# A change to a kernel

A Trainium2 kernel in Tile. Each change is traced through the code before it is run; then its result is given, and at the end why.

## The inputs

From the reference program:

~~~python
D_MODEL = 1024
BATCH = 1
SEQ = 512
DEPTH = 1
CHUNK = 64
Q_BLOCK = 128
D_FF = 2816
FFN_RES_WEIGHT = 0.5
ADA_SUBLAYERS = 3
ADA_WIDTH = ADA_SUBLAYERS * 3 * D_MODEL
MLA_HEADS = 8
MLA_Q_RANK = 256
MLA_KV_RANK = 128
MLA_NOPE = 64
MLA_ROPE = 32
MLA_V = 64
ROPE_THETA = 10000.0
CA_HEADS = 8
CA_HEAD_DIM = 64
CA_LEFT_CHUNKS = 8
CA_BAND = CA_LEFT_CHUNKS + 1
MAX_REL_DIST = 256
CA_WIDTH = CA_HEADS * CA_HEAD_DIM
MLA_OUT_WIDTH = MLA_HEADS * MLA_V
W_IN_COLS = MLA_Q_RANK + MLA_KV_RANK + MLA_ROPE + 3 * CA_WIDTH + 2 * D_MODEL
EPS = 1e-6
NEG_INF = -1e30
kernel_name = "hybrid_mla_chunkattn_macaron_adaln"
_drawn_inputs = setup_inputs
def setup_inputs(seed: int = 0) -> dict:
    key = jax.random.key(seed)
    ks = jax.random.split(key, 24)
    L, D = DEPTH, D_MODEL
    def w(k, shape, fan_in, mult=1.0):
        return jax.random.normal(k, shape, jnp.float32) * (mult * fan_in ** -0.5)
    def gain(k, shape):
        return 1.0 + 0.1 * jax.random.normal(k, shape, jnp.float32)
    offsets = jax.random.randint(ks[2], (BATCH, 1), 0, 64, dtype=jnp.int32) * CHUNK
    positions = offsets + jnp.arange(SEQ, dtype=jnp.int32)[None, :]
    return {
        "x": jax.random.normal(ks[0], (BATCH, SEQ, D), jnp.float32),
        "c": jax.random.normal(ks[1], (BATCH, D), jnp.float32),
        "positions": positions,
        "w_ada": w(ks[3], (L, D, ADA_WIDTH), D),
        "b_ada": 0.1 * jax.random.normal(ks[4], (L, ADA_WIDTH), jnp.float32),
        "ffn1_norm": gain(ks[5], (L, D)),
        "ffn1_w_in": w(ks[6], (L, D, 2 * D_FF), D),
        "ffn1_w_out": w(ks[7], (L, D_FF, D), D_FF),
        "mix_norm": gain(ks[8], (L, D)),
        "w_in": w(ks[9], (L, D, W_IN_COLS), D),
        "mla_q_norm": gain(ks[10], (L, MLA_Q_RANK)),
        "mla_w_uq": w(ks[11], (L, MLA_Q_RANK, MLA_HEADS * (MLA_NOPE + MLA_ROPE)), MLA_Q_RANK),
        "mla_kv_norm": gain(ks[12], (L, MLA_KV_RANK)),
        "mla_w_ukv": w(ks[13], (L, MLA_KV_RANK, MLA_HEADS * (MLA_NOPE + MLA_V)), MLA_KV_RANK),
        "rel_bias": 0.5 * jax.random.normal(ks[14], (L, 2 * MAX_REL_DIST + 1, CA_HEADS), jnp.float32),
        "w_branch_a": w(ks[15], (L, MLA_OUT_WIDTH, D), MLA_OUT_WIDTH),
        "w_branch_b": w(ks[16], (L, CA_WIDTH, D), CA_WIDTH),
        "w_out": w(ks[17], (L, D, D), D),
        "ffn2_norm": gain(ks[18], (L, D)),
        "ffn2_w_in": w(ks[19], (L, D, 2 * D_FF), D),
        "ffn2_w_out": w(ks[20], (L, D_FF, D), D_FF),
        "final_norm": gain(ks[21], (D,)),
    }
def setup_inputs(seed=0):
    import zlib
    import numpy as np
    out = dict(_drawn_inputs(seed))
    spreads = {}
    factors = {'mix_norm': 2.803, 'mla_q_norm': 8.0, 'mla_kv_norm': 3.27}
    for name, (base, spread) in spreads.items():
        noise = np.random.default_rng([zlib.crc32(name.encode()), seed]).standard_normal(out[name].shape)
        drawn = base * np.exp(spread * noise) if base else spread * noise
        out[name] = __import__('jax').numpy.asarray(drawn.astype(out[name].dtype))
    for name, factor in factors.items():
        out[name] = (out[name] * factor).astype(out[name].dtype)
    return out
~~~

## The kernel

This version passes the check below. Parts that the changes do not touch are left out, as marked.

~~~python
import math
from contextlib import ExitStack
import numpy as np
import concourse.bass as bass
import concourse.tile as tile
from concourse import mybir
from concourse.masks import make_identity
F32 = mybir.dt.float32
F32R = mybir.dt.float32r
I32 = mybir.dt.int32
AF = mybir.ActivationFunctionType
ALU = mybir.AluOpType
AX = mybir.AxisListType
PSUM = bass.MemoryType.PSUM
P = 128
S = 512
D = 1024
NT = S // P
KT = D // P
FF = 2816
NF = FF // P
F0 = 3
HEADS = 8
NOPE, ROPE = 64, 32
QD = NOPE + ROPE
HROPE = ROPE // 2
LAT = 256 + 128 + 32
EPS = 1e-6
BIG = 1e30
MLA_SCALE = QD ** -0.5
CA_SCALE = 64 ** -0.5
COL_FFN1, COL_MIX, COL_FFN2, COL_Q, COL_KV, COL_C = 0, 8, 16, 24, 26, 27
NCOL = 35
def split_bits(value, bits, parts):
    out = []
    for _ in range(parts - 1):
        _, e = math.frexp(value)
        q = 2.0 ** (e - bits)
        piece = math.floor(value / q) * q
        out.append(piece)
        value -= piece
    out.append(float(np.float32(value)))
    return out
class Block:
    def __init__(self, tc, io, ctx):
        self.tc, self.nc, self.io = tc, tc.nc, io
        nc = self.nc
        self.fix = ctx.enter_context(tc.tile_pool(name="fix", bufs=1))
        self.ring = ctx.enter_context(tc.tile_pool(name="ring", bufs=3))
        self.ps = ctx.enter_context(tc.tile_pool(name="ps", bufs=2, space=PSUM))
        fix = self.fix
        self.x = fix.tile([P, NT, D], F32, tag="x16", name="x_sb")
        dram = ctx.enter_context(tc.tile_pool(name="dram", bufs=1, space=bass.MemoryType.DRAM))
        self.x_home = [dram.tile([P, D], F32, name=f"x_home{t}") for t in range(NT)]
        self.hH = fix.tile([P, KT, S], F32R, name="h_hi")
        self.hL = fix.tile([P, KT, S], F32R, name="h_lo")
        self.ident = fix.tile([P, P], F32, name="ident")
        self.ones = fix.tile([P, P], F32R, name="ones")
        self.cols = fix.tile([P, NCOL], F32, name="cols_sb")
        self.cact = fix.tile([P, KT], F32, name="cact")
        self.neghalf = fix.tile([P, 4], F32, name="neghalf")
        self.scale = [fix.tile([P, KT], F32, name=f"scale{i}") for i in range(3)]
        self.shift = [fix.tile([P, KT], F32, name=f"shift{i}") for i in range(3)]
        self.cos = fix.tile([P, NT, HROPE], F32, name="cos_sb")
        self.sin = fix.tile([P, NT, HROPE], F32, name="sin_sb")
        self.ss = fix.tile([P, NT, 2], F32, name="ss")
        self.rstd = fix.tile([P, NT], F32, name="rstd")
        make_identity(nc, self.ident)
        nc.gpsimd.memset(self.ones.bitcast(F32), 1.0)
        nc.gpsimd.memset(self.neghalf, -0.5)
    def bank(self, tag):
        return self.ps.tile([P, 512], F32, tag=tag, name="ps_" + tag, bufs={"mm": 3, "o": 1}.get(tag, 2))
    def sc4(self, shape=(P, D), dtype=F32):
        return self.ring.tile(list(shape), dtype, tag="sc4", name="sc4")
    def raw(self, n, src):
        t = self.ring.tile([P, n], F32, tag="raw", name="raw", bufs=4)
        self.nc.sync.dma_start(t, src)
        return t
    def split(self, src, hi, lo, low_engine=None):
        nc = self.nc
        nc.scalar.copy(hi, src)
        (low_engine or nc.vector).tensor_tensor(lo, src, hi.bitcast(F32), op=ALU.subtract)
    def unit(self, n, src, low_engine=None):
        raw = self.raw(n, src)
        hi = self.ring.tile([P, n], F32R, tag="wh", name="wh")
        lo = self.ring.tile([P, n], F32R, tag="wl", name="wl")
        self.split(raw, hi, lo, low_engine or self.low_engine)
        return hi, lo
    def mm3(self, ps, lhs, rhs, start, stop):
        (lh, ll), (rh, rl) = lhs, rhs
        mm = self.nc.tensor.matmul
        mm(ps, lh, rh, start=start, stop=False)
        mm(ps, lh, rl, start=False, stop=False)
        mm(ps, ll, rh, start=False, stop=stop)
    def rsqrt(self, out, mean):
        nc = self.nc
        n = mean.shape[-1]
        nc.gpsimd.tensor_tensor(out, mean, self.neghalf[:, :n], op=ALU.pow)
    def square_half(self, t, hf, junk):
        self.nc.scalar.activation(
            junk, self.x[:, t, hf * 512:(hf + 1) * 512], AF.Square,
            scale=1.0 / 32.0, accum_out=self.ss[:, t, hf:hf + 1])
    def token_rstd(self, t):
        nc = self.nc
        nc.vector.tensor_scalar(self.ss[:, t, 0:1], self.ss[:, t, 0:1], EPS, None, op0=ALU.add)
        nc.vector.tensor_tensor(self.ss[:, t, 0:1], self.ss[:, t, 0:1], self.ss[:, t, 1:2], op=ALU.add)
        self.rsqrt(self.rstd[:, t:t + 1], self.ss[:, t, 0:1])
    def norm_token(self, t, which, xn):
# ... lines 109 to 122 left out
        ts = slice(t * P, (t + 1) * P)
        self.split(h32, self.hH[:, :, ts], self.hL[:, :, ts])
    def ada_init(self, acc, n, src):
        self.nc.gpsimd.memset(acc[:, :n], 0.0)
        self.nc.scalar.dma_start(acc[0:1, :n], src)
    def ada_step(self, acc, j, w):
        self.nc.vector.scalar_tensor_tensor(acc, w, self.cact[:, j:j + 1], acc, op0=ALU.mult, op1=ALU.add)
    def ada_columns(self, acc, n, tag="t"):
        nc = self.nc
        res = self.ring.tile([P, KT], F32, tag="adac", name="adac", bufs=2)
        for g in range(0, n, 4):
            m = min(4, n - g)
            pt = self.bank(tag)
            for j in range(m):
                nc.tensor.transpose(pt[:, j * P:(j + 1) * P], acc[:, (g + j) * P:(g + j + 1) * P], self.ident)
            nc.vector.tensor_reduce(
                res[:, g:g + m], pt[:, :m * P].rearrange("p (j c) -> p j c", j=m), axis=AX.X, op=ALU.add)
        return res
    def ada_rows(self, acc, out):
        nc = self.nc
        hi, lo = self.sc4(dtype=F32R), self.sc4(dtype=F32R)
        self.split(acc, hi, lo)
        for hf in range(2):
            cs = slice(hf * 512, (hf + 1) * 512)
            ps = self.bank("t")
            nc.tensor.matmul(ps, self.ones, hi[:, cs], start=True, stop=False)
            nc.tensor.matmul(ps, self.ones, lo[:, cs], start=False, stop=True)
            nc.scalar.mul(out[:, cs], ps, 0.5)
    def ada_vector(self, pool, vec):
        io = self.io
        acc = pool.tile([P, D], F32, tag="ada", name="ada_acc")
# ... lines 154 to 157 left out
        layer, kind = divmod(vec, 3)
        if kind == 2:
            self.gate[layer] = self.fix.tile([P, D], F32, tag="gate", name="gate_bc", bufs=2)
# ... lines 161 to 168 left out
    def vectors(self, pool, vecs):
        for vec in vecs:
            yield from self.ada_vector(pool, vec)
    @staticmethod
    def advance(gen, n):
        for _ in range(n):
            next(gen, None)
    def set_scale(self, layer, ks, res):
        col = (COL_FFN1, COL_MIX, COL_FFN2)[layer]
        self.nc.vector.scalar_tensor_tensor(
            self.scale[layer][:, ks], res, 1.0, self.cols[:, col + ks.start:col + ks.stop],
            op0=ALU.add, op1=ALU.mult)
    def rope_angles(self):
        nc, io = self.nc, self.io
        n = NT * HROPE
        work = self.sc4((P, 4, n))
        pos_i = self.ring.tile([P, NT], I32, tag="posi", name="pos_i", bufs=1)
# ... lines 186 to 203 left out
        sin = self.sin.rearrange("p t f -> p (t f)")
        cos = self.cos.rearrange("p t f -> p (t f)")
        nc.scalar.activation(sin, ang, AF.Sin)
        nc.scalar.activation(q, ang, AF.Sin, scale=0.5)
        nc.vector.tensor_tensor(q, q, q, op=ALU.mult)
        nc.vector.tensor_scalar(cos, q, -2.0, 1.0, op0=ALU.mult, op1=ALU.add)
    def start(self, pool):
        nc, io = self.nc, self.io
        nc.scalar.dma_start(self.cols, io["cols"])
        xns = []
        for t in range(NT):
            nc.sync.dma_start(self.x[:, t], io["x"][t * P:(t + 1) * P])
            xn = pool.tile([P, D], F32, tag="act", name="xn0", bufs=NF)
# ... lines 217 to 223 left out
        for k in range(KT):
            acc = pool.tile([P, D], F32, tag="act", name="ada0", bufs=NF)
# ... lines 226 to 244 left out
    def swiglu(self, pool, psg, psu):
        nc = self.nc
        sc = self.sc4((P, 2, S))
        nc.scalar.activation(sc[:, 0], psg, AF.Silu)
        nc.vector.tensor_tensor(sc[:, 1], sc[:, 0], psu, op=ALU.mult)
        act = pool.tile([P, 2, S], F32R, tag="act", name="act", bufs=NF)
        self.split(sc[:, 1], act[:, 0], act[:, 1])
        return act
    def ffn_up(self, pool, w1, fs, side, early=0):
        jobs = [(f, gu) for f in fs for gu in range(2)]
        ps, units, acts = {}, {}, []
        def mms(job, ns):
            hi, lo = units[job]
            for k in range(KT):
                cs = slice(k * P, (k + 1) * P)
                self.mm3(ps[job][:, ns], (hi[:, cs], lo[:, cs]), (self.hH[:, k, ns], self.hL[:, k, ns]),
                         k == 0, k == KT - 1)
# ... lines 262 to 277 left out
        return acts
    def down(self, lhs, nk, w2, gate, tail, after):
        nc = self.nc
        nu = nk // 2
        def mms(u, unit, t, ps):
            hi, lo = unit
            for j in range(2):
                k = 2 * u + j
                cs = slice(j * 512, (j + 1) * 512)
                self.mm3(ps[t], lhs(k, t), (hi[:, cs], lo[:, cs]), k == 0, k == nk - 1)
        for hf in range(2):
            cs = slice(hf * 512, (hf + 1) * 512)
            ps = [self.bank(tag) for tag in (("mm", "mm", "mm", "o") if hf else ("s", "s", "t", "t"))]
            held = []
            for u in range(nu):
                unit = self.unit(D, w2[hf][:, 2 * u:2 * u + 2])
                if u < nu - tail:
                    for t in range(NT):
                        mms(u, unit, t, ps)
                else:
                    held.append((u, unit))
            for t in range(NT):
                for u, unit in held:
                    mms(u, unit, t, ps)
                y32 = self.sc4()
                y = y32[:, cs]
                nc.vector.tensor_tensor(y, ps[t], gate[:, cs], op=ALU.mult)
                nc.vector.tensor_tensor(self.x[:, t, cs], self.x[:, t, cs], y, op=ALU.add)
                self.square_half(t, hf, y)
                if hf:
                    self.token_rstd(t)
                    after(t, y32)
    def v_parts(self, mp, v, h):
        nc = self.nc
        vs = mp.tile([P, NT, P], F32R, tag="vs", name="vs", bufs=2)
        o = (h % 2) * 64
        src = v[:, :, h * 64:(h + 1) * 64]
        hi, lo = vs[:, :, o:o + 64], vs[:, :, 64 - o:128 - o]
        nc.scalar.copy(hi, src)
        nc.gpsimd.tensor_tensor(lo, src, hi.bitcast(F32), op=ALU.subtract)
        return vs
    def attend(self, mp, h, scores, mask, v, out):
        nc = self.nc
        probs = self.sc4((P, 10 * P))
        st = mp.tile([P, 16], F32, tag="stat", name="stat", bufs=3)
        offs = []
        for qi in range(NT):
            n = (qi + 1) * P
            o = P * (qi * (qi + 1) // 2)
            offs.append(o)
            s = self.bank("s")
            scores(s, qi, n)
            p = probs[:, o:o + n]
            low, tot, inv = (st[:, 4 * qi + i:4 * qi + i + 1] for i in range(3))
            nc.vector.tensor_tensor_reduce(
                p, s[:, :n], mask[:, (NT - 1 - qi) * P:], 1.0, 3.0e38, ALU.add, ALU.min, low)
            nc.scalar.activation(p, p, AF.Exp, scale=-1.0, bias=low, accum_out=tot)
            nc.vector.reciprocal(inv, tot)
            nc.vector.tensor_scalar(p, p, inv, None, op0=ALU.mult)
        vs = self.v_parts(mp, v, h)
        o = self.bank("o")
        for kb in range(NT):
            n = (NT - kb) * P
            pt = self.bank("t")
            for i, qi in enumerate(range(kb, NT)):
                nc.tensor.transpose(
                    pt[:, i * P:(i + 1) * P], probs[:, offs[qi] + kb * P:offs[qi] + (kb + 1) * P], self.ident)
            ph = mp.tile([P, 512], F32R, tag="pt_hi", name="pt_hi", bufs=2)
            pl = mp.tile([P, 512], F32R, tag="pt_lo", name="pt_lo", bufs=2)
            nc.scalar.copy(ph[:, :n], pt[:, :n])
            nc.vector.tensor_tensor(pl[:, :n], pt[:, :n], ph[:, :n].bitcast(F32), op=ALU.subtract)
            nc.tensor.matmul(o[:, kb * P:], vs[:, kb], ph[:, :n], start=kb == 0, stop=False)
            nc.tensor.matmul(o[:, kb * P:], vs[:, kb], pl[:, :n], start=False, stop=kb == NT - 1)
        if h % 2 == 0:
            self.o32 = mp.tile([P, 512], F32, tag="o32", name="o32", bufs=2)
        b = (h % 2) * 64
        main, rest = slice(b, b + 64), slice(64 - b, 128 - b)
        nc.scalar.copy(self.o32[main], o[rest])
        nc.vector.tensor_tensor(self.o32[main], o[main], self.o32[main], op=ALU.add)
        if h % 2:
            self.split(self.o32, out[0][:, h // 2], out[1][:, h // 2])
    def project(self, ps, src):
        hi, lo = self.unit(D, src)
        for k in range(KT):
            cs = slice(k * P, (k + 1) * P)
            self.mm3(ps, (hi[:, cs], lo[:, cs]), (self.hH[:, k], self.hL[:, k]), k == 0, k == KT - 1)
    def latents(self, mp, t, wlat, lat_hi, lat_lo, kpe):
        nc = self.nc
        ts = slice(t * P, (t + 1) * P)
        ps = self.bank("s")
        for k in range(KT):
            self.mm3(ps[:, :LAT], (self.hH[:, k, ts], self.hL[:, k, ts]), (wlat[k // 4][0][:, k % 4], wlat[k // 4][1][:, k % 4]),
                     k == 0, k == KT - 1)
        st = mp.tile([P, 16], F32, tag="stat", name="stat", bufs=3)
        lat = self.sc4((P, 2, 384))
        nc.scalar.activation(lat[:, 0, :256], ps[:, :256], AF.Square, scale=1.0 / 16.0, accum_out=st[:, 0:1])
        nc.scalar.activation(lat[:, 0, 256:], ps[:, 256:384], AF.Square, accum_out=st[:, 1:2])
        nc.vector.tensor_scalar(st[:, 1:2], st[:, 1:2], 1.0 / 128.0, None, op0=ALU.mult)
        nc.vector.tensor_scalar(st[:, 0:2], st[:, 0:2], EPS, None, op0=ALU.add)
        self.rsqrt(st[:, 2:4], st[:, 0:2])
        nc.vector.tensor_scalar(lat[:, 0, :256], ps[:, :256], st[:, 2:3], None, op0=ALU.mult)
        nc.vector.tensor_scalar(lat[:, 0, 256:], ps[:, 256:384], st[:, 3:4], None, op0=ALU.mult)
        nc.scalar.copy(kpe[:, t], ps[:, 384:LAT])
        pt = self.bank("mm")
        for j in range(3):
            js = slice(j * P, (j + 1) * P)
            nc.tensor.transpose(pt[:, js], lat[:, 0, js], self.ident)
            nc.scalar.mul(lat[:, 1, js], pt[:, js], self.cols[:, COL_Q + j:COL_Q + j + 1])
        self.split(lat[:, 1].rearrange("p (j c) -> p j c", j=3), lat_hi[:, :, ts], lat_lo[:, :, ts])
    def rotate(self, mp, v, cos, sin, shape):
        x1, x2 = v
        rot = mp.tile([P, 4] + shape, F32, tag="rot", name="rot", bufs=1)
        a, b, c, d = (rot[:, i] for i in range(4))
        tt = self.nc.gpsimd.tensor_tensor
        tt(a, x1, cos, op=ALU.mult)
        tt(b, x2, sin, op=ALU.mult)
        tt(c, x1, sin, op=ALU.mult)
        tt(d, x2, cos, op=ALU.mult)
        tt(x1, a, b, op=ALU.subtract)
        tt(x2, c, d, op=ALU.add)
    def x6(self, shape, dtype, name):
        return self.mp.tile(shape, dtype, tag="x6", name=name, bufs=4)
    def x8(self, shape, dtype, name):
        return self.mp.tile(shape, dtype, tag="x8", name=name, bufs=5)
    def mla_inputs(self, wlat):
        nc, io, mp = self.nc, self.io, self.mp
        lat_hi, lat_lo = (self.x6([P, 3, S], F32R, "lat_" + p) for p in "hl")
        kpe = mp.tile([P, NT, ROPE], F32, name="kpe")
        for t in range(NT):
            nc.scalar.dma_start(self.x_home[t], self.x[:, t])
            self.latents(mp, t, wlat, lat_hi, lat_lo, kpe)
        for t in range(NT):
            self.rotate(mp, (kpe[:, t, :HROPE], kpe[:, t, HROPE:]), self.cos[:, t], self.sin[:, t], [HROPE])
        q_tok = [self.x6([P, 2, 768], F32, "q_tok") for _ in range(2)]
        k_tok = self.x8([P, NT, 512], F32, "k_tok")
        v_a = mp.tile([P, NT, 512], F32, tag="v", name="v_a", bufs=1)
        wq = [self.unit(768, io["w_uq"][:, k]) for k in range(2)]
        for t in range(NT):
            ts = slice(t * P, (t + 1) * P)
            q = q_tok[t // 2][:, t % 2]
            for g in range(2):
                ps = self.bank("mm")
                gs = slice(g * 384, (g + 1) * 384)
                for k in range(2):
                    self.mm3(ps[:, :384], (lat_hi[:, k, ts], lat_lo[:, k, ts]), (wq[k][0][:, gs], wq[k][1][:, gs]),
                             k == 0, k == 1)
                nc.scalar.mul(q[:, gs], ps[:, :384], -MLA_SCALE)
            v = q.rearrange("p (h d) -> p h d", h=HEADS)
            cos = self.cos[:, t].unsqueeze(1).to_broadcast([P, HEADS, HROPE])
            sin = self.sin[:, t].unsqueeze(1).to_broadcast([P, HEADS, HROPE])
            self.rotate(mp, (v[:, :, NOPE:NOPE + HROPE], v[:, :, NOPE + HROPE:]), cos, sin, [HEADS, HROPE])
        wkv = self.unit(D, io["w_ukv"])
        for t in range(NT):
            ts = slice(t * P, (t + 1) * P)
            for g, dst in enumerate((k_tok, v_a)):
                ps = self.bank("mm")
                gs = slice(g * 512, (g + 1) * 512)
                self.mm3(ps, (lat_hi[:, 2, ts], lat_lo[:, 2, ts]), (wkv[0][:, gs], wkv[1][:, gs]), True, True)
                nc.scalar.copy(dst[:, t], ps)
        return q_tok, k_tok, kpe, v_a
    def ca_pair(self, pr):
        nc, io = self.nc, self.io
        pair = [self.x6([P, 3, S], F32R, f"ca_{i}") for i in range(2)]
        for kind in range(2):
            ps = self.bank("mm")
            self.project(ps, io["w_ca"][kind, pr])
            for i, st in enumerate(pair):
                m, o = slice(i * 64, i * 64 + 64), slice(64 - i * 64, 128 - i * 64)
                if kind == 0:
                    nc.scalar.mul(st[m, 0], ps[m], -CA_SCALE)
                    nc.vector.scalar_tensor_tensor(
                        st[o, 0], ps[m], -CA_SCALE, st[m, 0].bitcast(F32), op0=ALU.mult, op1=ALU.subtract)
                else:
                    nc.scalar.copy(st[m, 1], ps[m])
                    nc.scalar.copy(st[o, 1], ps[m])
                    nc.vector.tensor_tensor(st[m, 2], ps[m], st[m, 1].bitcast(F32), op=ALU.subtract)
                    nc.vector.tensor_tensor(st[o, 2], ps[m], st[m, 1].bitcast(F32), op=ALU.subtract)
        return pair
    def branch(self, o, src):
        unit = None
        for m in range(KT):
            if m % 2 == 0:
                unit = self.unit(D, src[:, m:m + 2])
            ps = self.bank("mm")
            for k in range(4):
                cs = slice((m % 2) * 512 + k * P, (m % 2) * 512 + (k + 1) * P)
                self.mm3(ps, (unit[0][:, cs], unit[1][:, cs]), (o[0][:, k], o[1][:, k]), k == 0, k == 3)
            yield m, ps
    def mix(self, after):
        nc, io, mp = self.nc, self.io, self.mp
        wlat = []
        for u in range(2):
            hi, lo = (self.x8([P, 4, LAT], F32R, f"wlat_{p}") for p in "hl")
            for j in range(2):
                js = slice(2 * j, 2 * j + 2)
                raw = self.raw(2 * LAT, io["w_lat"][:, 4 * u + 2 * j:4 * u + 2 * j + 2])
                self.split(raw.rearrange("p (k c) -> p k c", k=2), hi[:, js], lo[:, js])
            wlat.append((hi, lo))
        self.low_engine = nc.gpsimd
        q_tok, k_tok, kpe, v_a = self.mla_inputs(wlat)
        gate = self.fix.tile([P, KT, S], F32, tag="x16", name="gate_a")
        zmask = mp.tile([P, 512], F32, tag="mask", name="zmask", bufs=2)
        nc.gpsimd.memset(zmask, 0.0)
        nc.gpsimd.memset(zmask[:64, 448:], BIG)
        kT = self.x8([P, 2, 2, S], F32R, "kT")
        qTs = self.x8([P, 2, 2, S], F32R, "qT")
        pk = self.bank("t")
        for t in range(NT):
            nc.tensor.transpose(pk[:ROPE, t * P:(t + 1) * P], kpe[:, t], self.ident)
        for i in range(2):
            nc.scalar.copy(kT[NOPE:QD, i, 0], pk[:ROPE])
            nc.vector.tensor_tensor(kT[NOPE:QD, i, 1], pk[:ROPE], kT[NOPE:QD, i, 0].bitcast(F32), op=ALU.subtract)
        o_a = [self.x8([P, 4, S], F32R, "o_a" + p) for p in "hl"]
        for h in range(HEADS):
            kh, kl = kT[:, h % 2, 0], kT[:, h % 2, 1]
            qh, ql = qTs[:QD, h % 2, 0], qTs[:QD, h % 2, 1]
            pq, pk = self.bank("t"), self.bank("t")
            for t in range(NT):
                ts = slice(t * P, (t + 1) * P)
                nc.tensor.transpose(pq[:QD, ts], q_tok[t // 2][:, t % 2, h * QD:(h + 1) * QD], self.ident)
                nc.tensor.transpose(pk[:NOPE, ts], k_tok[:, t, h * NOPE:(h + 1) * NOPE], self.ident)
            nc.scalar.copy(qh, pq[:QD])
            nc.vector.tensor_tensor(ql, pq[:QD], qh.bitcast(F32), op=ALU.subtract)
            nc.scalar.copy(kh[:NOPE], pk[:NOPE])
            nc.vector.tensor_tensor(kl[:NOPE], pk[:NOPE], kh[:NOPE].bitcast(F32), op=ALU.subtract)
            def scores(s, qi, n):
                qs = slice(qi * P, (qi + 1) * P)
                self.mm3(s[:, :n], (qh[:, qs], ql[:, qs]), (kh[:QD, :n], kl[:QD, :n]), True, True)
            self.attend(mp, h, scores, zmask, v_a, o_a)
        pairs = [self.ca_pair(0)]
        for m in range(KT):
            ps = self.bank("mm")
            self.project(ps, io["w_gate"][0, m])
            nc.scalar.activation(gate[:, m], ps, AF.Tanh, scale=0.5)
        v_b = mp.tile([P, NT, 512], F32, tag="v", name="v_b", bufs=1)
        for c in range(2):
            units = [self.unit(D, io["w_cav"][c][:, 4 * u:4 * u + 4]) for u in range(2)]
            for t in range(NT):
                ts = slice(t * P, (t + 1) * P)
                ps = self.bank("mm")
                for k in range(KT):
                    hi, lo = units[k // 4]
                    cs = slice(k % 4 * 256, (k % 4 + 1) * 256)
                    self.mm3(ps[:, :256], (self.hH[:, k, ts], self.hL[:, k, ts]), (hi[:, cs], lo[:, cs]), k == 0, k == KT - 1)
                nc.scalar.copy(v_b[:, t, c * 256:(c + 1) * 256], ps[:, :256])
        pairs.append(self.ca_pair(1))
        o_b = [self.x8([P, 4, S], F32R, "o_b" + p) for p in "hl"]
        for h in range(HEADS):
            if h % 2 == 0 and h // 2 > 1:
                pairs.append(self.ca_pair(h // 2))
            st = pairs[h // 2][h % 2]
            bias = mp.tile([P, 512], F32, tag="mask", name="bias", bufs=2)
            nc.scalar.dma_start(bias, io["rel"][h])
            nc.gpsimd.tensor_scalar(bias, bias, -1.0, 0.0, op0=ALU.mult, op1=ALU.add)
            nc.gpsimd.memset(bias[:64, 448:], BIG)
            def scores(s, qi, n):
                qs = slice(qi * P, (qi + 1) * P)
                nc.tensor.matmul(s[:, :n], st[:, 0, qs], st[:, 1, :n], start=True, stop=False)
                nc.tensor.matmul(s[:, :n], st[:, 0, qs], st[:, 2, :n], start=False, stop=True)
            self.attend(mp, h, scores, bias, v_b, o_b)
        for m, ps in self.branch(o_a, io["w_br_a"]):
            nc.vector.scalar_tensor_tensor(gate[:, m], gate[:, m], 1.0, ps, op0=ALU.add, op1=ALU.mult)
        merged = []
        for i in range(3):
            new = self.x6 if i < 2 else self.x8
            merged.append([new([P, 3, S], F32R, "merged_" + p) for p in "hl"])
        for m, ps in self.branch(o_b, io["w_br_b"]):
            pg = self.bank("mm")
            self.project(pg, io["w_gate"][1, m])
            tb = self.sc4((P, 2, 512))
            nc.scalar.activation(tb[:, 0], pg, AF.Tanh, scale=0.5)
            nc.vector.scalar_tensor_tensor(tb[:, 1], tb[:, 0], 1.0, ps, op0=ALU.add, op1=ALU.mult)
            nc.gpsimd.tensor_tensor(tb[:, 0], tb[:, 1], gate[:, m], op=ALU.add)
            self.split(tb[:, 0], merged[m // 3][0][:, m % 3], merged[m // 3][1][:, m % 3])
        self.low_engine = nc.vector
        self.x = self.fix.tile([P, NT, D], F32, tag="x16", name="x_back")
        for t in range(NT):
            nc.scalar.dma_start(self.x[:, t], self.x_home[t])
        def lhs(k, t):
            ts = slice(t * P, (t + 1) * P)
            return merged[k // 3][0][:, k % 3, ts], merged[k // 3][1][:, k % 3, ts]
        self.down(lhs, KT, io["w_out"], self.gate[1], 2, after)
    def build(self):
        nc, io, tc = self.nc, self.io, self.tc
        self.gate = {}
        self.low_engine = nc.vector
        with tc.tile_pool(name="ffn1", bufs=1) as fp:
            banks = self.start(fp)
            acts = [self.swiglu(fp, banks[2 * i], banks[2 * i + 1]) for i in range(F0)]
            self.rope_angles()
            gen = self.vectors(fp, (2, 4, 3, 5, 7, 6))
            acts = acts + self.ffn_up(fp, io["w1a"], range(F0, NF), lambda f: self.advance(gen, 3))
            self.advance(gen, 99)
            def lhs(k, t):
                ts = slice(t * P, (t + 1) * P)
                return acts[k][:, 0, ts], acts[k][:, 1, ts]
            self.down(lhs, NF, io["w2a"], self.gate[0], 3, lambda t, xn: self.norm_token(t, 1, xn))
        with tc.tile_pool(name="mix", bufs=1, reuse_waits="tile") as mp:
            self.mp = mp
            self.mix(lambda t, xn: self.norm_token(t, 2, xn))
        with tc.tile_pool(name="ffn2", bufs=1, reuse_waits="tile") as fp:
            fin = self.fix.tile([P, D], F32, tag="gate", name="final_gain", bufs=2)
            nc.scalar.dma_start(fin, io["final"].to_broadcast([P, D]))
            def finish(t, o32):
                for hf in range(2):
                    cs = slice(hf * 512, (hf + 1) * 512)
                    o = o32[:, cs]
                    nc.vector.scalar_tensor_tensor(
                        o, self.x[:, t, cs], self.rstd[:, t:t + 1], fin[:, cs], op0=ALU.mult, op1=ALU.mult)
                    nc.sync.dma_start(io["out"][t * P:(t + 1) * P, cs], o)
            gen2 = self.vectors(fp, (8,))
            acts2 = self.ffn_up(fp, io["w1b"], range(NF), lambda f: self.advance(gen2, f >= 4), early=3)
            self.advance(gen2, 99)
            def lhs2(k, t):
                ts = slice(t * P, (t + 1) * P)
                return acts2[k][:, 0, ts], acts2[k][:, 1, ts]
            self.down(lhs2, NF, io["w2b"], self.gate[2], 3, finish)
def emit(tc, io):
    with ExitStack() as ctx:
        Block(tc, io, ctx).build()
# ... lines 598 to 624 left out
    out["w_ca"] = c(np.stack([tiles(w[:, LAT:LAT + 512]), tiles(w[:, LAT + 512:LAT + 1024])]))
    out["w_cav"] = c(kmaj(w[:, LAT + 1024:LAT + 1536]).reshape(P, KT, 2, 256).transpose(2, 0, 1, 3))
    g0 = LAT + 1536
    out["w_gate"] = c(np.stack([tiles(w[:, g0:g0 + D]), tiles(w[:, g0 + D:g0 + 2 * D])]))
# ... lines 629 to 639 left out
FREQ = (
# ... lines 641 to 644 left out
def kernel(**inputs):
# ... lines 646 to 649 left out
    io = {}
    for name, v in arrays.items():
        io[name] = nc.dram_tensor(name, v.shape, mybir.dt.from_np(v.dtype), kind="ExternalInput").ap()
    io["out"] = nc.dram_tensor("out", (S, D), F32, kind="ExternalOutput").ap()
# ... lines 654 to 658 left out
~~~

## The check

Each version is built for the chip and then run in the instruction-level simulator with its race detector on. The run must end, and the outputs must be finite and agree with the reference within bounds. A version can fail by a data race, a semaphore race, a deadlock, NaN or inf, wrong values, a read of memory that it has not written, or a refusal by the build. The simulator fills memory that was never written with NaN and refuses most reads of bytes that still belong to an earlier tile. Tile gives a tile its slot at its first write; tiles of one tag take their slots in the order in which the code first writes them, while other ready work may be reordered; a deadlock over slots is found when the kernel is built.

## Change 1, to the kernel above

~~~diff
--- before.py
+++ after.py
@@ -41,6 +41,82 @@
         value -= piece
     out.append(float(np.float32(value)))
     return out
+class Head:
+    def __init__(self, blk, h, scores, mask, v, out):
+        self.blk, self.nc, self.h, self.scores_into, self.mask, self.out = blk, blk.nc, h, scores, mask, out
+        mp = blk.mp
+        self.probs = blk.sc4((P, 10 * P))
+        self.st = mp.tile([P, 16], F32, tag="stat", name="stat", bufs=3)
+        self.v = v
+        self.offs = [P * (qi * (qi + 1) // 2) for qi in range(NT)]
+        self.pts = {}
+    def scores(self, qi):
+        nc = self.nc
+        n, o = (qi + 1) * P, self.offs[qi]
+        s = self.blk.bank("s")
+        self.scores_into(s, qi, n)
+        p = self.probs[:, o:o + n]
+        low, tot, inv = (self.st[:, 4 * qi + i:4 * qi + i + 1] for i in range(3))
+        nc.vector.tensor_tensor_reduce(
+            p, s[:, :n], self.mask[:, (NT - 1 - qi) * P:], 1.0, 3.0e38, ALU.add, ALU.min, low)
+        nc.scalar.activation(p, p, AF.Exp, scale=-1.0, bias=low, accum_out=tot)
+        nc.vector.reciprocal(inv, tot)
+        nc.vector.tensor_scalar(p, p, inv, None, op0=ALU.mult)
+    def turn(self, kb):
+        nc, mp = self.nc, self.blk.mp
+        n = (NT - kb) * P
+        pt = self.blk.bank("t")
+        for i, qi in enumerate(range(kb, NT)):
+            o = self.offs[qi] + kb * P
+            nc.tensor.transpose(pt[:, i * P:(i + 1) * P], self.probs[:, o:o + P], self.blk.ident)
+        ph = mp.tile([P, 512], F32R, tag="pt_hi", name="pt_hi", bufs=2)
+        pl = mp.tile([P, 512], F32R, tag="pt_lo", name="pt_lo", bufs=2)
+        nc.scalar.copy(ph[:, :n], pt[:, :n])
+        nc.vector.tensor_tensor(pl[:, :n], pt[:, :n], ph[:, :n].bitcast(F32), op=ALU.subtract)
+        self.pts[kb] = ph, pl
+    def values(self, kb):
+        mm = self.nc.tensor.matmul
+        if kb == 0:
+            self.vs = self.blk.v_parts(self.blk.mp, self.v, self.h)
+            self.o = self.blk.bank("o")
+        n = (NT - kb) * P
+        for i, part in enumerate(self.pts[kb]):
+            mm(self.o[:, kb * P:], self.vs[:, kb], part[:, :n], start=kb == 0 and i == 0, stop=kb == NT - 1 and i == 1)
+    def finish(self):
+        nc, blk, h = self.nc, self.blk, self.h
+        if h % 2 == 0:
+            blk.o32 = blk.mp.tile([P, 512], F32, tag="o32", name="o32", bufs=2)
+        o32, b = blk.o32, (h % 2) * 64
+        main, rest = slice(b, b + 64), slice(64 - b, 128 - b)
+        nc.scalar.copy(o32[main], self.o[rest])
+        nc.vector.tensor_tensor(o32[main], self.o[main], o32[main], op=ALU.add)
+        if h % 2:
+            blk.split(o32, self.out[0][:, h // 2], self.out[1][:, h // 2])
+class Fill:
+    def __init__(self, ahead):
+        self.jobs, self.ready, self.run, self.ahead = [], [], None, ahead
+    def add(self, prepare, run):
+        self.jobs.append((prepare, run))
+    def look(self, n):
+        while self.jobs and len(self.ready) < n:
+            prepare, run = self.jobs.pop(0)
+            self.ready.append((run, prepare()))
+    def __call__(self, n):
+        while n > 0:
+            if self.run is None:
+                self.look(1)
+                if not self.ready:
+                    return
+                run, units = self.ready.pop(0)
+                self.run = run(units)
+                self.look(self.ahead)
+            try:
+                next(self.run)
+                n -= 1
+            except StopIteration:
+                self.run = None
+    def drain(self):
+        self(1 << 30)
 class Block:
     def __init__(self, tc, io, ctx):
         self.tc, self.nc, self.io = tc, tc.nc, io
@@ -316,52 +392,31 @@
         nc.scalar.copy(hi, src)
         nc.gpsimd.tensor_tensor(lo, src, hi.bitcast(F32), op=ALU.subtract)
         return vs
-    def attend(self, mp, h, scores, mask, v, out):
-        nc = self.nc
-        probs = self.sc4((P, 10 * P))
-        st = mp.tile([P, 16], F32, tag="stat", name="stat", bufs=3)
-        offs = []
-        for qi in range(NT):
-            n = (qi + 1) * P
-            o = P * (qi * (qi + 1) // 2)
-            offs.append(o)
-            s = self.bank("s")
-            scores(s, qi, n)
-            p = probs[:, o:o + n]
-            low, tot, inv = (st[:, 4 * qi + i:4 * qi + i + 1] for i in range(3))
-            nc.vector.tensor_tensor_reduce(
-                p, s[:, :n], mask[:, (NT - 1 - qi) * P:], 1.0, 3.0e38, ALU.add, ALU.min, low)
-            nc.scalar.activation(p, p, AF.Exp, scale=-1.0, bias=low, accum_out=tot)
-            nc.vector.reciprocal(inv, tot)
-            nc.vector.tensor_scalar(p, p, inv, None, op0=ALU.mult)
-        vs = self.v_parts(mp, v, h)
-        o = self.bank("o")
-        for kb in range(NT):
-            n = (NT - kb) * P
-            pt = self.bank("t")
-            for i, qi in enumerate(range(kb, NT)):
-                nc.tensor.transpose(
-                    pt[:, i * P:(i + 1) * P], probs[:, offs[qi] + kb * P:offs[qi] + (kb + 1) * P], self.ident)
-            ph = mp.tile([P, 512], F32R, tag="pt_hi", name="pt_hi", bufs=2)
-            pl = mp.tile([P, 512], F32R, tag="pt_lo", name="pt_lo", bufs=2)
-            nc.scalar.copy(ph[:, :n], pt[:, :n])
-            nc.vector.tensor_tensor(pl[:, :n], pt[:, :n], ph[:, :n].bitcast(F32), op=ALU.subtract)
-            nc.tensor.matmul(o[:, kb * P:], vs[:, kb], ph[:, :n], start=kb == 0, stop=False)
-            nc.tensor.matmul(o[:, kb * P:], vs[:, kb], pl[:, :n], start=False, stop=kb == NT - 1)
-        if h % 2 == 0:
-            self.o32 = mp.tile([P, 512], F32, tag="o32", name="o32", bufs=2)
-        b = (h % 2) * 64
-        main, rest = slice(b, b + 64), slice(64 - b, 128 - b)
-        nc.scalar.copy(self.o32[main], o[rest])
-        nc.vector.tensor_tensor(self.o32[main], o[main], self.o32[main], op=ALU.add)
-        if h % 2:
-            self.split(self.o32, out[0][:, h // 2], out[1][:, h // 2])
-    def project(self, ps, src):
-        hi, lo = self.unit(D, src)
-        for k in range(KT):
-            cs = slice(k * P, (k + 1) * P)
-            self.mm3(ps, (hi[:, cs], lo[:, cs]), (self.hH[:, k], self.hL[:, k]), k == 0, k == KT - 1)
-    def latents(self, mp, t, wlat, lat_hi, lat_lo, kpe):
+    def projection(self, src, evacuate):
+        def run(unit):
+            hi, lo = unit
+            ps = self.bank("mm")
+            for k in range(KT):
+                cs = slice(k * P, (k + 1) * P)
+                self.mm3(ps, (hi[:, cs], lo[:, cs]), (self.hH[:, k], self.hL[:, k]), k == 0, k == KT - 1)
+                if k == KT - 1:
+                    evacuate(ps)
+                yield
+        self.fill.add(lambda: self.unit(D, src), run)
+    def branch(self, o, src, evacuate):
+        def run(unit, m0):
+            hi, lo = unit
+            for m in (m0, m0 + 1):
+                ps = self.bank("mm")
+                for k in range(4):
+                    cs = slice((m - m0) * 512 + k * P, (m - m0) * 512 + (k + 1) * P)
+                    self.mm3(ps, (hi[:, cs], lo[:, cs]), (o[0][:, k], o[1][:, k]), k == 0, k == 3)
+                    if k == 3:
+                        evacuate(m, ps)
+                    yield
+        return [(lambda m0=m0: self.unit(D, src[:, m0:m0 + 2]), lambda unit, m0=m0: run(unit, m0)) for m0 in range(0, KT, 2)]
+    def latents(self, t, wlat, lat_hi, lat_lo, kpe):
+        mp = self.mp
         nc = self.nc
         ts = slice(t * P, (t + 1) * P)
         ps = self.bank("s")
@@ -378,6 +433,7 @@
         nc.vector.tensor_scalar(lat[:, 0, :256], ps[:, :256], st[:, 2:3], None, op0=ALU.mult)
         nc.vector.tensor_scalar(lat[:, 0, 256:], ps[:, 256:384], st[:, 3:4], None, op0=ALU.mult)
         nc.scalar.copy(kpe[:, t], ps[:, 384:LAT])
+        yield
         pt = self.bank("mm")
         for j in range(3):
             js = slice(j * P, (j + 1) * P)
@@ -400,19 +456,21 @@
     def x8(self, shape, dtype, name):
         return self.mp.tile(shape, dtype, tag="x8", name=name, bufs=5)
     def mla_inputs(self, wlat):
-        nc, io, mp = self.nc, self.io, self.mp
+        nc, io, mp, fill = self.nc, self.io, self.mp, self.fill
         lat_hi, lat_lo = (self.x6([P, 3, S], F32R, "lat_" + p) for p in "hl")
         kpe = mp.tile([P, NT, ROPE], F32, name="kpe")
-        for t in range(NT):
-            nc.scalar.dma_start(self.x_home[t], self.x[:, t])
-            self.latents(mp, t, wlat, lat_hi, lat_lo, kpe)
-        for t in range(NT):
-            self.rotate(mp, (kpe[:, t, :HROPE], kpe[:, t, HROPE:]), self.cos[:, t], self.sin[:, t], [HROPE])
         q_tok = [self.x6([P, 2, 768], F32, "q_tok") for _ in range(2)]
         k_tok = self.x8([P, NT, 512], F32, "k_tok")
         v_a = mp.tile([P, NT, 512], F32, tag="v", name="v_a", bufs=1)
-        wq = [self.unit(768, io["w_uq"][:, k]) for k in range(2)]
-        for t in range(NT):
+        wq, wkv = [], []
+        def load():
+            wq.extend(self.unit(768, io["w_uq"][:, k]) for k in range(2))
+            raw = self.raw(D, io["w_ukv"])
+            for g in range(2):
+                parts = [mp.tile([P, 512], F32R, tag=tag, name="wkv", bufs=2) for tag in ("pt_hi", "pt_lo")]
+                self.split(raw[:, g * 512:(g + 1) * 512], *parts, self.low_engine)
+                wkv.append(parts)
+        def queries(t):
             ts = slice(t * P, (t + 1) * P)
             q = q_tok[t // 2][:, t % 2]
             for g in range(2):
@@ -426,22 +484,47 @@
             cos = self.cos[:, t].unsqueeze(1).to_broadcast([P, HEADS, HROPE])
             sin = self.sin[:, t].unsqueeze(1).to_broadcast([P, HEADS, HROPE])
             self.rotate(mp, (v[:, :, NOPE:NOPE + HROPE], v[:, :, NOPE + HROPE:]), cos, sin, [HEADS, HROPE])
-        wkv = self.unit(D, io["w_ukv"])
-        for t in range(NT):
+        def keys_values(t):
             ts = slice(t * P, (t + 1) * P)
             for g, dst in enumerate((k_tok, v_a)):
                 ps = self.bank("mm")
-                gs = slice(g * 512, (g + 1) * 512)
-                self.mm3(ps, (lat_hi[:, 2, ts], lat_lo[:, 2, ts]), (wkv[0][:, gs], wkv[1][:, gs]), True, True)
+                self.mm3(ps, (lat_hi[:, 2, ts], lat_lo[:, 2, ts]), wkv[g], True, True)
                 nc.scalar.copy(dst[:, t], ps)
+        parts = []
+        for t in range(NT):
+            nc.scalar.dma_start(self.x_home[t], self.x[:, t])
+            parts.append(self.latents(t, wlat, lat_hi, lat_lo, kpe))
+        first = lambda t: next(parts[t])
+        def second(t):
+            next(parts[t], None)
+            self.rotate(mp, (kpe[:, t, :HROPE], kpe[:, t, HROPE:]), self.cos[:, t], self.sin[:, t], [HROPE])
+        first(0)
+        first(1)
+        load()
+        second(0)
+        first(2)
+        second(1)
+        queries(0)
+        keys_values(0)
+        first(3)
+        second(2)
+        queries(1)
+        keys_values(1)
+        fill(3)
+        second(3)
+        queries(2)
+        keys_values(2)
+        fill(4)
+        queries(3)
+        keys_values(3)
         return q_tok, k_tok, kpe, v_a
     def ca_pair(self, pr):
         nc, io = self.nc, self.io
-        pair = [self.x6([P, 3, S], F32R, f"ca_{i}") for i in range(2)]
-        for kind in range(2):
-            ps = self.bank("mm")
-            self.project(ps, io["w_ca"][kind, pr])
-            for i, st in enumerate(pair):
+        pair = []
+        def evacuate(kind, ps):
+            if not pair:
+                pair.extend(self.x6([P, 3, S], F32R, f"ca_{i}") for i in range(2))
+            for i, st in enumerate(pair[:2]):
                 m, o = slice(i * 64, i * 64 + 64), slice(64 - i * 64, 128 - i * 64)
                 if kind == 0:
                     nc.scalar.mul(st[m, 0], ps[m], -CA_SCALE)
@@ -452,17 +535,55 @@
                     nc.scalar.copy(st[o, 1], ps[m])
                     nc.vector.tensor_tensor(st[m, 2], ps[m], st[m, 1].bitcast(F32), op=ALU.subtract)
                     nc.vector.tensor_tensor(st[o, 2], ps[m], st[m, 1].bitcast(F32), op=ALU.subtract)
+            if kind:
+                pair.append(None)
+        for kind in range(2):
+            self.projection(io["w_ca"][kind, pr], lambda ps, kind=kind: evacuate(kind, ps))
         return pair
-    def branch(self, o, src):
-        unit = None
-        for m in range(KT):
-            if m % 2 == 0:
-                unit = self.unit(D, src[:, m:m + 2])
-            ps = self.bank("mm")
-            for k in range(4):
-                cs = slice((m % 2) * 512 + k * P, (m % 2) * 512 + (k + 1) * P)
-                self.mm3(ps, (unit[0][:, cs], unit[1][:, cs]), (o[0][:, k], o[1][:, k]), k == 0, k == 3)
-            yield m, ps
+    def ca_values(self, v_b):
+        nc, io = self.nc, self.io
+        def run(units, c):
+            for t in range(NT):
+                ts = slice(t * P, (t + 1) * P)
+                ps = self.bank("mm")
+                for k in range(KT):
+                    hi, lo = units[k // 4]
+                    cs = slice(k % 4 * 256, (k % 4 + 1) * 256)
+                    self.mm3(ps[:, :256], (self.hH[:, k, ts], self.hL[:, k, ts]), (hi[:, cs], lo[:, cs]), k == 0, k == KT - 1)
+                    if k == KT - 1:
+                        nc.scalar.copy(v_b[:, t, c * 256:(c + 1) * 256], ps[:, :256])
+                    yield
+        for c in range(2):
+            self.fill.add(lambda c=c: [self.unit(D, io["w_cav"][c][:, 4 * u:4 * u + 4]) for u in range(2)],
+                          lambda units, c=c: run(units, c))
+    def cycle(self, cur, nxt, steps):
+        fill = self.fill
+        if nxt:
+            nxt = nxt()
+        fill(steps[0])
+        cur.turn(0)
+        fill(steps[1])
+        cur.turn(1)
+        if nxt:
+            nxt.scores(0)
+            nxt.scores(1)
+        fill(steps[2])
+        cur.values(0)
+        if nxt:
+            nxt.scores(2)
+        fill(steps[3])
+        cur.turn(2)
+        cur.values(1)
+        fill(steps[4])
+        if nxt:
+            nxt.scores(3)
+        cur.turn(3)
+        fill(steps[5])
+        cur.values(2)
+        cur.values(3)
+        cur.finish()
+        fill(steps[6])
+        return nxt
     def mix(self, after):
         nc, io, mp = self.nc, self.io, self.mp
         wlat = []
@@ -474,8 +595,28 @@
                 self.split(raw.rearrange("p (k c) -> p k c", k=2), hi[:, js], lo[:, js])
             wlat.append((hi, lo))
         self.low_engine = nc.gpsimd
+        fill = self.fill = Fill(2)
+        with self.tc.manual_schedule(engines={mybir.EngineType.PE}):
+            merged = self.attention(wlat)
+        self.low_engine = nc.vector
+        self.x = self.fix.tile([P, NT, D], F32, tag="x16", name="x_back")
+        for t in range(NT):
+            nc.scalar.dma_start(self.x[:, t], self.x_home[t])
+        def lhs(k, t):
+            ts = slice(t * P, (t + 1) * P)
+            return merged[k // 3][0][:, k % 3, ts], merged[k // 3][1][:, k % 3, ts]
+        self.down(lhs, KT, io["w_out"], self.gate[1], 2, after)
+    def attention(self, wlat):
+        nc, io, mp, fill = self.nc, self.io, self.mp, self.fill
+        gate = []
+        def gate_a(m, ps):
+            if not gate:
+                gate.append(self.fix.tile([P, KT, S], F32, tag="x16", name="gate_a"))
+            nc.scalar.activation(gate[0][:, m], ps, AF.Tanh, scale=0.5)
+        pairs = [self.ca_pair(0)]
+        for m in range(KT):
+            self.projection(io["w_gate"][0, m], lambda ps, m=m: gate_a(m, ps))
         q_tok, k_tok, kpe, v_a = self.mla_inputs(wlat)
-        gate = self.fix.tile([P, KT, S], F32, tag="x16", name="gate_a")
         zmask = mp.tile([P, 512], F32, tag="mask", name="zmask", bufs=2)
         nc.gpsimd.memset(zmask, 0.0)
         nc.gpsimd.memset(zmask[:64, 448:], BIG)
@@ -488,13 +629,15 @@
             nc.scalar.copy(kT[NOPE:QD, i, 0], pk[:ROPE])
             nc.vector.tensor_tensor(kT[NOPE:QD, i, 1], pk[:ROPE], kT[NOPE:QD, i, 0].bitcast(F32), op=ALU.subtract)
         o_a = [self.x8([P, 4, S], F32R, "o_a" + p) for p in "hl"]
-        for h in range(HEADS):
+        def mla_head(h):
             kh, kl = kT[:, h % 2, 0], kT[:, h % 2, 1]
             qh, ql = qTs[:QD, h % 2, 0], qTs[:QD, h % 2, 1]
             pq, pk = self.bank("t"), self.bank("t")
             for t in range(NT):
                 ts = slice(t * P, (t + 1) * P)
                 nc.tensor.transpose(pq[:QD, ts], q_tok[t // 2][:, t % 2, h * QD:(h + 1) * QD], self.ident)
+            for t in range(NT):
+                ts = slice(t * P, (t + 1) * P)
                 nc.tensor.transpose(pk[:NOPE, ts], k_tok[:, t, h * NOPE:(h + 1) * NOPE], self.ident)
             nc.scalar.copy(qh, pq[:QD])
             nc.vector.tensor_tensor(ql, pq[:QD], qh.bitcast(F32), op=ALU.subtract)
@@ -503,28 +646,10 @@
             def scores(s, qi, n):
                 qs = slice(qi * P, (qi + 1) * P)
                 self.mm3(s[:, :n], (qh[:, qs], ql[:, qs]), (kh[:QD, :n], kl[:QD, :n]), True, True)
-            self.attend(mp, h, scores, zmask, v_a, o_a)
-        pairs = [self.ca_pair(0)]
-        for m in range(KT):
-            ps = self.bank("mm")
-            self.project(ps, io["w_gate"][0, m])
-            nc.scalar.activation(gate[:, m], ps, AF.Tanh, scale=0.5)
-        v_b = mp.tile([P, NT, 512], F32, tag="v", name="v_b", bufs=1)
-        for c in range(2):
-            units = [self.unit(D, io["w_cav"][c][:, 4 * u:4 * u + 4]) for u in range(2)]
-            for t in range(NT):
-                ts = slice(t * P, (t + 1) * P)
-                ps = self.bank("mm")
-                for k in range(KT):
-                    hi, lo = units[k // 4]
-                    cs = slice(k % 4 * 256, (k % 4 + 1) * 256)
-                    self.mm3(ps[:, :256], (self.hH[:, k, ts], self.hL[:, k, ts]), (hi[:, cs], lo[:, cs]), k == 0, k == KT - 1)
-                nc.scalar.copy(v_b[:, t, c * 256:(c + 1) * 256], ps[:, :256])
-        pairs.append(self.ca_pair(1))
-        o_b = [self.x8([P, 4, S], F32R, "o_b" + p) for p in "hl"]
-        for h in range(HEADS):
-            if h % 2 == 0 and h // 2 > 1:
-                pairs.append(self.ca_pair(h // 2))
+            return Head(self, h, scores, zmask, v_a, o_a)
+        def ca_head(h):
+            while len(pairs[h // 2]) < 3:
+                fill(1)
             st = pairs[h // 2][h % 2]
             bias = mp.tile([P, 512], F32, tag="mask", name="bias", bufs=2)
             nc.scalar.dma_start(bias, io["rel"][h])
@@ -534,29 +659,50 @@
                 qs = slice(qi * P, (qi + 1) * P)
                 nc.tensor.matmul(s[:, :n], st[:, 0, qs], st[:, 1, :n], start=True, stop=False)
                 nc.tensor.matmul(s[:, :n], st[:, 0, qs], st[:, 2, :n], start=False, stop=True)
-            self.attend(mp, h, scores, bias, v_b, o_b)
-        for m, ps in self.branch(o_a, io["w_br_a"]):
-            nc.vector.scalar_tensor_tensor(gate[:, m], gate[:, m], 1.0, ps, op0=ALU.add, op1=ALU.mult)
+            return Head(self, h, scores, bias, v_b, o_b)
+        cur = mla_head(0)
+        fill(5)
+        for qi in range(NT):
+            cur.scores(qi)
+            fill(1)
+        for h in range(1, HEADS):
+            cur = self.cycle(cur, lambda: mla_head(h), (2, 2, 1, 1, 2, 1, 1))
+        v_b = mp.tile([P, NT, 512], F32, tag="v", name="v_b", bufs=1)
+        o_b = [self.x8([P, 4, S], F32R, "o_b" + p) for p in "hl"]
+        self.ca_values(v_b)
+        pairs.append(self.ca_pair(1))
+        def gated_a(m, ps):
+            nc.vector.scalar_tensor_tensor(gate[0][:, m], gate[0][:, m], 1.0, ps, op0=ALU.add, op1=ALU.mult)
+        ya = self.branch(o_a, io["w_br_a"], gated_a)
+        fill.jobs += ya[:2]
+        pairs.append(self.ca_pair(2))
+        fill.jobs += ya[2:]
+        pairs.append(self.ca_pair(3))
+        cur = self.cycle(cur, lambda: ca_head(0), (3, 3, 4, 4, 6, 6, 6))
+        fill(32)
+        for h in range(1, HEADS):
+            cur = self.cycle(cur, lambda: ca_head(h), (1, 1, 2, 2, 1, 2, 1))
         merged = []
         for i in range(3):
             new = self.x6 if i < 2 else self.x8
             merged.append([new([P, 3, S], F32R, "merged_" + p) for p in "hl"])
-        for m, ps in self.branch(o_b, io["w_br_b"]):
-            pg = self.bank("mm")
-            self.project(pg, io["w_gate"][1, m])
-            tb = self.sc4((P, 2, 512))
-            nc.scalar.activation(tb[:, 0], pg, AF.Tanh, scale=0.5)
+        tbs = {}
+        def gate_b(m, ps):
+            tbs[m] = self.sc4((P, 2, 512))
+            nc.scalar.activation(tbs[m][:, 0], ps, AF.Tanh, scale=0.5)
+        def merge(m, ps):
+            tb = tbs.pop(m)
             nc.vector.scalar_tensor_tensor(tb[:, 1], tb[:, 0], 1.0, ps, op0=ALU.add, op1=ALU.mult)
-            nc.gpsimd.tensor_tensor(tb[:, 0], tb[:, 1], gate[:, m], op=ALU.add)
+            nc.gpsimd.tensor_tensor(tb[:, 0], tb[:, 1], gate[0][:, m], op=ALU.add)
             self.split(tb[:, 0], merged[m // 3][0][:, m % 3], merged[m // 3][1][:, m % 3])
-        self.low_engine = nc.vector
-        self.x = self.fix.tile([P, NT, D], F32, tag="x16", name="x_back")
-        for t in range(NT):
-            nc.scalar.dma_start(self.x[:, t], self.x_home[t])
-        def lhs(k, t):
-            ts = slice(t * P, (t + 1) * P)
-            return merged[k // 3][0][:, k % 3, ts], merged[k // 3][1][:, k % 3, ts]
-        self.down(lhs, KT, io["w_out"], self.gate[1], 2, after)
+        yb = self.branch(o_b, io["w_br_b"], merge)
+        for m in range(KT):
+            self.projection(io["w_gate"][1, m], lambda ps, m=m: gate_b(m, ps))
+            if m % 2:
+                fill.jobs.append(yb[m // 2])
+        self.cycle(cur, None, (3, 2, 2, 2, 2, 2, 0))
+        fill.drain()
+        return merged
     def build(self):
         nc, io, tc = self.nc, self.io, self.tc
         self.gate = {}
~~~

### Trace

1. The hunks in order.
- `Head` replaces `attend`: tags sc4, stat, pt_hi, pt_lo, vs, o32; banks s, t, o.
- `Fill` is a job queue: units prepared ahead, matmul groups issued in steps.
- `projection` queues a job and `branch` returns a list of jobs, each with a `run` that is a generator on bank mm; `latents` gains a `yield`.
- `mla_inputs` is interleaved; wkv moves from wh/wl to pt_hi/pt_lo.
- `ca_pair` and `ca_values` are queued; x6 and v tiles are written from evacuations.
- `cycle` overlaps two heads.
- `mix`/`attention` put PE under `manual_schedule`; merged, gate_a and tbs move into closures.

2. `Fill` accounting. A `projection` yields 8 times and evacuates at k=7 before that yield, so the eighth step includes the evacuation. StopIteration does not decrement n, and an empty queue returns. First jobs: pair 0 is 16 steps, the eight gates 64, so 80. Supply: fill(3)+fill(4)+fill(5)+4 = 16, plus seven cycles of 2+2+1+1+2+1+1 = 10, so 86. All 80 run before `ca_head(0)`, and `len(pairs[0])` is 3 through the appended `None`. Closed.

3. Does the mm bank held across other work lock up PE? The pair 0 projection opens its bank at `fill(3)` and reaches only k=6 by `fill(4)`. Meanwhile `second(3)`, `queries(2)`, `keys_values(2)`, `queries(3)`, `keys_values(3)` take mm banks nine times in all. mm has 3 buffers: one stays held, two circulate, each evacuated by ScalarE without help from the held one. Slots come from a free pool, not by fixed rotation, so the held bank is simply skipped. The held group's bits are untouched, since the other groups lie in other banks. Banks total s 2 + t 2 + mm 3 + o 1 = 8.

4. Weight units, tags wh/wl, 3 buffers. wq0 and wq1 take two in `load()`. At `fill(3)` the running unit takes the third; `self.look(self.ahead)` prepares two more, which need wq released. wq is last read by `queries(3)`, issued after `fill(4)`. Does PE need the fourth unit earlier? No: steps 1 to 7 use only the third. `fill(5)` finishes it, then moves on after `queries(3)`. The waiting copies are not ready, and other ScalarE and GpSimd work may pass them.
With ca_values a job has two units: running c0 (2), ready c1 (2) and pair 1 (1), five against 3 slots. c1's second unit waits on c0's first, last read at t=3, before any c1 matmul in PE order. Use order equals first-write order, so no cycle arises.

5. x6, 4 buffers, by first write: lat_hi, lat_lo, q_tok0, q_tok1, ca pair 0 (step 8, inside `fill(5)`). `keys_values(3)`, the last reader of lat, precedes it. Pair 1 takes the q_tok slots, last read by `mla_head(7)`.
The second queue: ca_values 64 steps, pair 1 to 80, ya[:2] to 96, pair 2 to 112, ya[2:] to 128, pair 3 to 144. The crossing cycle gives 3+3+4+4+6+6+6 = 32, plus `fill(32)`: 64. Cycle 1 ends at 74; `ca_head(2)` fills to 80. Cycles 2 and 3 reach 100; `ca_head(4)` fills to 112. Pair 2's first write at step 104 follows heads 0 and 1. Cycles 4 and 5 reach 132; `ca_head(6)` fills to 144. Pair 3's first write at 136 follows heads 2 and 3. Closed by these counts.

6. Tag v, one buffer. In the crossing cycle 3+3+4 = 10 steps come before `cur.values(0)`, while the first `nc.scalar.copy(v_b...)` is emitted at step 8. Head 7's `v_parts` reads v_a only later. Is v_a overwritten? A slot is given at first write and the release waits on all accessors, so v_b waits for that read. Does that wait hold itself up? `v_parts` needs v_a and a vs slot (bufs 2, head 5's is finished), not v_b. Steps 9 and 10 use a second mm bank, so PE reaches values(0). The ScalarE copy of `v_parts` is ready while v_b's is not, and ready work may go first. Further fills before it cannot exist, so the three mm banks suffice. No cycle.

7. x8, 5 buffers: four wlat, k_tok, then kT, qT, o_a pair over the wlat slots, after `first(3)`. o_b takes two of k_tok, kT, qT, freed after head 7's scores; it is first written at ca head 1's finish. merged[2] takes the remaining one and an o_a slot, with ya finished at step 128. x16: gate_a follows the x_home stores; x_back follows the last merge.

8. sc4, 3 buffers: latents hold at most two at once (0,1, then 1,2, then 2,3). Heads hold probs cur and nxt, leaving one free. In the last cycle 13 fill steps give gate 0 and five of gate 1, so only tb0 joins probs7. Afterwards each pair of gates is followed by its `yb`, so at most two tbs live; `tbs.pop(m)` finds its entry each time.

9. pt_hi/pt_lo, 2 buffers: turn 0, turn 1, values 0, turn 2, values 1, turn 3, values 2 and 3. Each reuse comes after its reader. wkv holds both until `keys_values(3)`, before the first turn. Each wkv entry is two [128,512] F32R tiles, matching gs of the old unit.

10. Values and order. All four `scores` of a head precede its `turn(0)`; `values(0)` creates vs and o; starts fall only at kb=0, i=0, which covers all 512 columns, so later narrower groups add. kT/qT half h%2 is rewritten only after head h-2's scores. zmask serves until MLA head 7, whose scores end before `bias` of head 1 needs its slot. `branch` indexes m-m0 in 0..1, as m%2 did. yb reads o_b after the final `cur.finish()`, since 13 is below the 16 steps of two gates; ya reads o_a after head 7.

11. Operands. GpSimd subtracts only SBUF raws; PSUM reads stay with ScalarE and VectorE, and the Trainium skill's PSUM page bars GpSimd and DMA from it, which holds here. Cross-engine PSUM access goes through tiles that Tile tracks by bank. Late-bound names are fixed by defaults (`kind=kind`, `m=m`, `m0=m0`); the head lambdas run at once.

12. Weighing. No fault stands. The riskiest access is v_b's write emitted before v_a's last read: slot release on all accessors closes it, with `v_parts` independent of v_b. The second is the held mm bank, closed by free-pool allocation. The lines left out do not bear on these tags. The forecast is that the version builds and agrees; the remaining doubt lies in a slot deadlock under fixed PE order.

Verdict before the run: it passes the check (chance of passing: 77 in 100).

### Result

The version passed the check.

## Why change 1 passed

A near version read memory that it had not written, or went out of bounds:

~~~text
RuntimeError: Attempt to read data for sbuf tensor v_b_4402 (id: 554) accessed memory that's potentially conflicting with
  - v_a_2985 (line 463, 
~~~

From that version to this one:

~~~diff
--- before.py
+++ after.py
@@ -48,5 +48,5 @@
         self.probs = blk.sc4((P, 10 * P))
         self.st = mp.tile([P, 16], F32, tag="stat", name="stat", bufs=3)
-        self.vs = blk.v_parts(mp, v, h)
+        self.v = v
         self.offs = [P * (qi * (qi + 1) // 2) for qi in range(NT)]
         self.pts = {}
@@ -78,4 +78,5 @@
         mm = self.nc.tensor.matmul
         if kb == 0:
+            self.vs = self.blk.v_parts(self.blk.mp, self.v, self.h)
             self.o = self.blk.bank("o")
         n = (NT - kb) * P
~~~

The riskiest place is `v_b`, which shares the one slot of tag `v` with `v_a` and is written by queued jobs. `ca_head(0)` is built by `nxt = nxt()` at the top of the crossing cycle, before any `ca_values` step has run.

The near version called `v_parts` in `Head.__init__`. For `ca_head(0)` its reads of `v_b` were therefore emitted with zero steps done, while the first `nc.scalar.copy(v_b...)` comes at step 8. The message fits: the read of `v_b` met memory still tied to `v_a`. The part of it that is printed does not name the reading instruction, but `v_parts` is the only reader of `v_b`.

The passing version stores `self.v` and calls `v_parts` inside `values(0)`. For that head this comes one cycle later. By then 3+3+4+4+6+6+6 = 32 steps, `fill(32)` and 1+1+2 more have been requested. The two `ca_values` jobs have 2·4·8 = 64 steps, so every column of `v_b` is written in code order first.

The move also puts head 7's read of `v_a` after the first `v_b` copy in code order. Ten steps precede that `values(0)`. The `v_b` copy must wait for the release of `v_a`, and PE needs only a second mm bank to get there.

The deciding rule, from the check's text, is that a tile gets its slot at its first write and the simulator refuses most reads of bytes that still belong to an earlier tile.

The trace in hindsight. The forecast was right. Step 6 looked at the right tile and followed the single `v` slot through the crossing cycle.

It examined only `v_b`'s write against `v_a`'s last read. Step 5 counted the 64 steps, but no step tied them to the first read of `v_b`, which is the fault of the near version.

Step 11 has one false sentence: "GpSimd subtracts only SBUF raws". `v_parts` also subtracts slices of `v` there and `rotate` subtracts products; all of them are in SBUF. The trace's numbers recount correctly.

Step 12's "The lines left out do not bear on these tags" is a guess, since `norm_token` and `ada_vector` are not fully printed.

The pass settles the doubt about a slot deadlock under fixed PE order for the build and simulator; a chip was not run.

To carry over. When a tile's writes move into a job queue, count the steps issued before each reader's first emitted read, including reads made in a constructor. When its slot is shared, also check that the previous tile's last read does not depend on the new write.
